# A change to a kernel

A Trainium2 kernel in Tile. Each change is traced through the code before it is run; then its result is given, and at the end why.

## The inputs

From the reference program:

~~~python
D_MODEL = 1024
BATCH = 1
SEQ = 256
DEPTH = 2
HEAD_DIM = 64
A_Q_HEADS = 8
A_KV_HEADS = 2
A_BLOCK = 128
WINDOW = 128
ROPE_THETA = 10000.0
B_HEADS = 8
GRID_W = 64
NA_MAX_KH = 8
NA_KW = 16
NA_QBLOCK_W = 16
NA_SPAN_W = 2 * NA_KW
A_Q_DIM = A_Q_HEADS * HEAD_DIM
A_KV_DIM = A_KV_HEADS * HEAD_DIM
B_DIM = B_HEADS * HEAD_DIM
ATTN_IN = A_Q_DIM + 2 * A_KV_DIM + 3 * B_DIM
ATTN_OUT = A_Q_DIM + B_DIM
SSM_D_INNER = 2 * D_MODEL
SSM_HEAD_DIM = 64
SSM_HEADS = SSM_D_INNER // SSM_HEAD_DIM
SSM_GROUPS = 8
SSM_STATE = 128
SSM_CONV = 5
SSM_CHUNK = 128
SSM_CONV_DIM = SSM_D_INNER + 2 * SSM_GROUPS * SSM_STATE
SSM_IN = SSM_D_INNER + SSM_CONV_DIM + 2 * SSM_HEADS
D_FF = 4 * D_MODEL
DN_ALPHA = (2 * DEPTH) ** 0.25
DN_BETA = (8 * DEPTH) ** -0.25
LN_EPS = 1e-5
RMS_EPS = 1e-5
NEG_INF = -1e30
N_ATTN_LAYERS = (DEPTH + 1) // 2
N_SSM_LAYERS = DEPTH // 2
MIX_WIDTH = D_MODEL
CONV_CH = MIX_WIDTH // 2
CONV_GROUPS = 8
CONV_K = 31
DIFF_WIDTH = MIX_WIDTH - CONV_CH
D_FF_2 = 2816
def setup_inputs(seed=0):
    out = dict(first_inputs(seed))
    for name, value in second_inputs(seed + 1).items():
        if name != "x":
            out[name + "_2"] = value
    return out
def setup_inputs(seed=0):
    import zlib
    import numpy as np
    out = dict(_drawn_inputs(seed))
    spreads = {}
    factors = {'attn_sink': 8.0,
     'attn_rpb': 8.0,
     'ssm_conv_b': 4.026,
     'ssm_D': 4.839,
     'ffn1_norm_2': 4.919,
     'mix_norm_2': 2.914,
     'conv_norm_2': 20.475,
     'q_norm_2': 6.886,
     'k_norm_2': 7.37,
     'lambda_q2_2': 6.746,
     'lambda_k2_2': 3.6,
     'subln_norm_2': 18.095,
     'ffn2_norm_2': 6.152,
     'conv_b_2': 5.845,
     'lambda_q1_2': 5.435}
    for name, (base, spread) in spreads.items():
        noise = np.random.default_rng([zlib.crc32(name.encode()), seed]).standard_normal(out[name].shape)
        drawn = base * np.exp(spread * noise) if base else spread * noise
        out[name] = __import__('jax').numpy.asarray(drawn.astype(out[name].dtype))
    for name, factor in factors.items():
        out[name] = (out[name] * factor).astype(out[name].dtype)
    return out
~~~

## The kernel

This version passes the check below. Parts that the changes do not touch are left out, as marked.

~~~python
import math
from contextlib import ExitStack
import numpy as np
import concourse.bass as bass
import concourse.tile as tile
from concourse import mybir
F32 = mybir.dt.float32
F32R = mybir.dt.float32r
AF = mybir.ActivationFunctionType
ALU = mybir.AluOpType
AX = mybir.AxisListType
PSUM = bass.MemoryType.PSUM
DRAM = bass.MemoryType.DRAM
T = 256
DM = 1024
KM = DM // 128
ALPHA = float(4 ** 0.25)
NEG = -1e30
DFF = 4096
DFF2 = 2816
ATTN_SCALE = 0.125
def dap(ap, offset, dims):
    return bass.AP(tensor=ap.tensor, offset=ap.offset + offset, ap=[list(d) for d in dims])
def row_bcast(ap, offset, n, parts=128):
    return dap(ap, offset, [[0, parts], [1, n]])
class Net:
    def __init__(self, tc, ctx, I, out):
        self.tc, self.nc, self.I, self.out = tc, tc.nc, I, out
        self.ctx = ctx
        pool = lambda **k: ctx.enter_context(tc.tile_pool(**k))
        self.const = pool(name="const", bufs=1)
        self.wst = pool(name="wst", bufs=3)
        self.wring = pool(name="wring", bufs=6)
        self.xp = pool(name="xp", bufs=1)
        self.hid = pool(name="hid", bufs=3)
        self.gv = pool(name="gv", bufs=3)
        self.sm = pool(name="sm", bufs=24)
        self.dram = pool(name="dram", bufs=1, space=DRAM)
        self.ps_acc = pool(name="ps_acc", bufs=4, space=PSUM)
        self.ps_up = pool(name="ps_up", bufs=2, space=PSUM)
        self.ps_tr = pool(name="ps_tr", bufs=2, space=PSUM)
        nc = self.nc
        self.ident = self.const.tile([128, 128], F32, name="ident")
        nc.gpsimd.dma_start(out=self.ident, in_=I["c_ident"])
        self.ones = self.const.tile([128, 128], F32, name="ones")
        nc.gpsimd.memset(self.ones, 1.0)
        self.neghalf = self.const.tile([128, 16], F32, name="neghalf")
        nc.gpsimd.memset(self.neghalf, -0.5)
        self.X = self.xp.tile([128, 2, DM], F32, name="X")
        self.xh = self.xp.tile([128, KM, T], F32R, name="xh")
        self.xl = self.xp.tile([128, KM, T], F32R, name="xl")
    def unit(self, srcs, a):
        nc = self.nc
        st = self.wst.tile([128, 2048], F32, tag="st", name="st")
# ... lines 55 to 61 left out
        half = a // 2
        res = []
        for i in range(2):
            h = self.wring.tile([128, 1024], F32R, tag="wh", name="wh")
            l = self.wring.tile([128, 1024], F32R, tag="wl", name="wl")
            hv = h[:, 0:half * b].rearrange("p (a b) -> p a b", a=half)
            lv = l[:, 0:half * b].rearrange("p (a b) -> p a b", a=half)
            s = v[:, i * half:(i + 1) * half, :]
            nc.scalar.copy(hv, s)
            nc.vector.tensor_tensor(lv, s, hv.bitcast(F32), op=ALU.subtract)
            for k in range(half):
                res.append((hv[:, k, :], lv[:, k, :]))
        return res
    def up_weights(self, segs):
        n = sum(w for _, _, w in segs)
        a = 8 if n <= 256 else 4
        ks = []
        for k0 in range(0, KM, a):
            srcs = [W[k0 * 128:(k0 + a) * 128, c:c + w].rearrange("(k p) c -> p k c", p=128) for W, c, w in segs]
            ks.append((k0, a, srcs))
        return n, ks
    def mm3(self, out, xh, xl, wh, wl, start, stop):
        mm = self.nc.tensor.matmul
        mm(out, xh, wh, start=start, stop=False)
        mm(out, xh, wl, start=False, stop=False)
        mm(out, xl, wh, start=False, stop=stop)
    def up(self, segs, t_outer=False, pool=None, tag="up"):
        n, ks = self.up_weights(segs)
        pool = pool or self.ps_up
        ps = [pool.tile([128, 512], F32, tag=tag, name=f"up{t}") for t in range(2)]
        def do(k, w, t):
            sl = slice(t * 128, (t + 1) * 128)
            self.mm3(ps[t][:, 0:n], self.xh[:, k, sl], self.xl[:, k, sl], w[0], w[1], k == 0, k == KM - 1)
        if t_outer:
            wk = []
            for k0, a, srcs in ks:
                wk += self.unit(srcs, a)
            for t in range(2):
                for k in range(KM):
                    do(k, wk[k], t)
        else:
            for k0, a, srcs in ks:
                for i, w in enumerate(self.unit(srcs, a)):
                    for t in range(2):
                        do(k0 + i, w, t)
        return ps
    def down_weights(self, W, k0):
        return self.unit([W[k0 * 128:(k0 + 2) * 128, :].rearrange("(k p) c -> p k c", p=128)], 2)
    def down_mm(self, acc, h, k, w, t, start, stop):
        sl = slice(t * 128, (t + 1) * 128)
        hh, hl = h[0][:, k, sl], h[1][:, k, sl]
        mm = self.nc.tensor.matmul
        c0, c1 = slice(0, 512), slice(512, 1024)
        mm(acc[t][0], hh, w[0][:, c0], start=start, stop=False)
        mm(acc[t][0], hh, w[1][:, c0], start=False, stop=False)
        mm(acc[t][1], hh, w[0][:, c1], start=start, stop=False)
        mm(acc[t][1], hh, w[1][:, c1], start=False, stop=False)
        mm(acc[t][0], hl, w[0][:, c0], start=False, stop=stop)
        mm(acc[t][1], hl, w[0][:, c1], start=False, stop=stop)
    def new_acc(self):
        return [[self.ps_acc.tile([128, 512], F32, tag="acc", name=f"acc{t}{c}") for c in range(2)] for t in range(2)]
    def down(self, acc, items, W, first, tail=None):
        for i in range(0, len(items), 2):
            ws = self.down_weights(W, items[i][2])
            for (h, k, wk), w in zip(items[i:i + 2], ws):
                for t in range(2):
                    self.down_mm(acc, h, k, w, t, first, False)
                first = False
    def down_tail(self, acc, items, W, first, finish):
        ws = []
        for i in range(0, len(items), 2):
            ws += self.down_weights(W, items[i][2])
        for t in range(2):
            for j, ((h, k, wk), w) in enumerate(zip(items, ws)):
                self.down_mm(acc, h, k, w, t, first and j == 0, j == len(items) - 1)
            finish(t)
    def split_T(self, src, n, dh, dl):
        nc = self.nc
        ps = self.ps_tr.tile([128, 512], F32, tag="tr", name="tr")
        for i in range(n):
            nc.tensor.transpose(ps[:, i * 128:(i + 1) * 128], src[:, i * 128:(i + 1) * 128], self.ident)
        v = ps[:, 0:n * 128].rearrange("p (a b) -> p a b", a=n)
        nc.scalar.copy(dh, v)
        nc.vector.tensor_tensor(dl, v, dh.bitcast(F32), op=ALU.subtract)
    def new_hid(self):
        hh = self.hid.tile([128, 4, T], F32R, tag="hh", name="hh")
        hl = self.hid.tile([128, 4, T], F32R, tag="hl", name="hl")
        return hh, hl
    def split_hid(self, h, src, n, t, k0=0):
        sl = slice(t * 128, (t + 1) * 128)
        self.split_T(src, n, h[0][:, k0:k0 + n, sl], h[1][:, k0:k0 + n, sl])
    def split_x(self, src, t, c):
        sl = slice(t * 128, (t + 1) * 128)
        self.split_T(src, 4, self.xh[:, 4 * c:4 * c + 4, sl], self.xl[:, 4 * c:4 * c + 4, sl])
    def load_row(self, ap, offset, n=DM, tag="g"):
        t = self.gv.tile([128, n], F32, tag=tag, name="gv")
        self.nc.gpsimd.dma_start(out=t, in_=row_bcast(ap, offset, n))
        return t
    def rsqrt(self, dst, src, eps):
        self.nc.vector.tensor_scalar(dst, src, eps, None, op0=ALU.add)
        self.pow_neg_half(dst)
    def pow_neg_half(self, dst):
        n = dst.shape[1]
        self.nc.gpsimd.tensor_tensor(dst, dst, self.neghalf[:, 0:n], op=ALU.pow)
    def post_ln(self, acc, g, b, transpose=True):
        nc = self.nc
        def finish(t):
            X = self.X
            st = self.sm.tile([128, 2, 6], F32, tag="tiny", name="bst")
            mv = self.sm.tile([128, 2], F32, tag="tiny", name="mv")
            rs = self.sm.tile([128, 1], F32, tag="tiny", name="rs")
            hv = [slice(0, 512), slice(512, 1024)]
            for c in range(2):
                nc.vector.scalar_tensor_tensor(X[:, t, hv[c]], X[:, t, hv[c]], ALPHA, acc[t][c], op0=ALU.mult, op1=ALU.add)
                nc.vector.bn_stats(st[:, c, :], X[:, t, hv[c]])
            nc.vector.bn_aggr(mv, st)
            self.rsqrt(rs, mv[:, 1:2], 1e-5)
            for c in range(2):
                x = X[:, t, hv[c]]
                nc.vector.scalar_tensor_tensor(x, x, mv[:, 0:1], g[:, hv[c]], op0=ALU.subtract, op1=ALU.mult)
                nc.vector.scalar_tensor_tensor(x, x, rs, b[:, hv[c]], op0=ALU.mult, op1=ALU.add)
                if transpose:
                    self.split_x(x, t, c)
        return finish
    def rms(self, t, g):
        nc = self.nc
        X = self.X
        ss = self.sm.tile([128, 2], F32, tag="tiny", name="ss")
        rs = self.sm.tile([128, 1], F32, tag="tiny", name="rs")
        for c in range(2):
            jk = self.sm.tile([128, 512], F32, tag="hn", bufs=2, name="jk")
            nc.scalar.activation(jk, X[:, t, c * 512:(c + 1) * 512], AF.Square, scale=1.0 / 32.0, accum_out=ss[:, c:c + 1])
        nc.vector.tensor_scalar(rs, ss[:, 0:1], ss[:, 1:2], 1e-6, op0=ALU.add, op1=ALU.add)
        self.pow_neg_half(rs)
        for c in range(2):
            sl = slice(c * 512, (c + 1) * 512)
            h = self.sm.tile([128, 512], F32, tag="hn", bufs=2, name="hn")
            nc.vector.scalar_tensor_tensor(h, X[:, t, sl], rs, g[:, sl], op0=ALU.mult, op1=ALU.mult)
            self.split_x(h, t, c)
    def residual_rms(self, acc, g, scale):
        nc = self.nc
        def finish(t):
            for c in range(2):
                x = self.X[:, t, c * 512:(c + 1) * 512]
                nc.vector.scalar_tensor_tensor(x, acc[t][c], scale, x, op0=ALU.mult, op1=ALU.add)
                if g is None:
                    self.nc.sync.dma_start(
                        out=self.out[0, t * 128:(t + 1) * 128, c * 512:(c + 1) * 512], in_=x)
            if g is not None:
                self.rms(t, g)
        return finish
    def mlp(self, W1, W2, finish_of):
        nc = self.nc
        NJ = DFF // 512
        acc = None
        hs = []
        with self.tc.tile_pool(name="mlp", bufs=2) as tp:
            for j in range(NJ):
                ps = self.up([(W1, j * 512, 512)], t_outer=(j == 0))
                h = self.new_hid()
                hs.append(h)
                for t in range(2):
                    r = tp.tile([128, 512], F32, tag="r", name="r")
                    s = tp.tile([128, 512], F32, tag="s", name="s")
# ... lines 226 to 228 left out
                if j == 0:
                    acc = self.new_acc()
                else:
                    self.down(acc, [(hs[j - 1], k, 4 * (j - 1) + k) for k in range(4)], W2, j == 1)
            self.down_tail(acc, [(hs[-1], k, 4 * (NJ - 1) + k) for k in range(4)], W2, False, finish_of(acc))
    def swiglu(self, Wg, Wu, Wd, finish_of):
        nc = self.nc
        chunks = [(c, min(512, DFF2 - c)) for c in range(0, DFF2, 512)]
        pend = []
        acc = None
        first = True
        with self.tc.tile_pool(name="ffn", bufs=2) as tp:
            for j, (c0, n) in enumerate(chunks):
                m = n // 128
                pg = self.up([(Wg, c0, n)], t_outer=(j == 0))
                sg = []
                for t in range(2):
                    s = tp.tile([128, 512], F32, tag=f"sg{t}", name="sg")
                    nc.scalar.activation(s[:, 0:n], pg[t][:, 0:n], AF.Silu)
                    sg.append(s)
                if pend:
                    self.down(acc, pend[:2], Wd, first)
                    first = False
                    pend = pend[2:]
                pu = self.up([(Wu, c0, n)])
                h = self.new_hid()
                for t in range(2):
                    s = sg[t][:, 0:n]
                    nc.vector.tensor_tensor(s, s, pu[t][:, 0:n], op=ALU.mult)
                    self.split_hid(h, s, m, t)
                if acc is None:
                    acc = self.new_acc()
                items = [(h, k, c0 // 128 + k) for k in range(m)]
# ... lines 262 to 268 left out
    def attn_prep(self, ap):
        nc, I = self.nc, self.I
        c = {}
        c["cos"] = ap.tile([128, 2, 32], F32, name="cos")
        c["sin"] = ap.tile([128, 2, 32], F32, name="sin")
        nc.gpsimd.dma_start(out=c["cos"], in_=I["c_cos"].rearrange("(t p) d -> p t d", p=128))
        nc.gpsimd.dma_start(out=c["sin"], in_=I["c_sin"].rearrange("(t p) d -> p t d", p=128))
        c["band"] = ap.tile([128, 2, T], F32, name="band")
        nc.gpsimd.dma_start(out=c["band"], in_=I["c_band"].rearrange("(t p) d -> p t d", p=128))
        c["sink"] = ap.tile([128, 8], F32, name="sink")
        nc.gpsimd.dma_start(out=c["sink"], in_=row_bcast(I["attn_sink"], 0, 8))
        c["nsink"] = ap.tile([128, 8], F32, name="nsink")
        nc.vector.tensor_scalar(c["nsink"], c["sink"], -1.0, None, op0=ALU.mult)
        n = 8 * 15 * 31
        sk = self.dram.tile([64, n], F32, name="rpb_skew")
        nc.gpsimd.dma_start(out=sk, in_=row_bcast(I["attn_rpb"], 0, n, 64))
        bt = ap.tile([128, 8, 6, 64], F32, name="rpb_bt")
# ... lines 286 to 291 left out
        nm = ap.tile([128, 64], F32, name="na_mask")
# ... lines 293 to 297 left out
    def transposes(self, dst, src, n, eng):
        nc = self.nc
        ps = self.ps_tr.tile([128, 512], F32, tag="tr", name="tr")
        for i in range(n):
            nc.tensor.transpose(ps[:, i * 128:(i + 1) * 128], src[:, i * 128:(i + 1) * 128], self.ident)
        eng(dst, ps[:, 0:n * 128].rearrange("p (a b) -> p a b", a=n))
    def rope(self, ap, c, ps, nh, t, outs):
# ... lines 305 to 308 left out
        m1 = ap.tile([128, nh, 2, 32], F32, tag="m1", bufs=1, name="m1")
        m2 = ap.tile([128, nh, 2, 32], F32, tag="m2", bufs=1, name="m2")
# ... lines 311 to 317 left out
    def softmax_pair(self, ap, t, a, j, q, k, bias, nmx, sums, nsink):
        nc = self.nc
        ps = self.ps_acc.tile([128, 2, T], F32, tag="acc", name="sc")
# ... lines 321 to 323 left out
        s = ap.tile([128, 2, T], F32, tag="s", bufs=3, name="s")
        nc.vector.scalar_tensor_tensor(s, ps, ATTN_SCALE, bias, op0=ALU.mult, op1=ALU.add)
        h2 = slice(4 * a + j, 4 * a + j + 3, 2)
        mx = self.sm.tile([128, 2], F32, tag="tiny", name="mx")
# ... lines 328 to 335 left out
        pt = ap.tile([128, 2, 2, 128], F32, tag="pt", bufs=8, name="pt")
# ... lines 337 to 339 left out
    def attn(self, finish_of):
        nc, I = self.nc, self.I
        W, Wo = I["attn_w_in"][0], I["attn_w_out"][0]
        with self.tc.tile_pool(name="attn", bufs=1) as ap:
            c = self.attn_prep(ap)
            qT = [ap.tile([128, 4, T], F32, name=f"qT{i}") for i in range(2)]
            kA = ap.tile([128, 2, T], F32, name="kA")
            kB = ap.tile([128, 4, T], F32, name="kB")
            vA = ap.tile([128, 2, 128], F32, name="vA")
            vB = ap.tile([128, 2, 512], F32, name="vB")
            def nat(name="nat"):
                return ap.tile([128, 512], F32, tag="nat", bufs=2, name=name)
# ... lines 352 to 363 left out
            def heads(t, part):
                nmx = self.sm.tile([128, 8], F32, tag="tiny", name="nmx")
                sums = self.sm.tile([128, 8], F32, tag="tiny", name="sums")
# ... lines 367 to 379 left out
                if part == 0:
                    es = self.sm.tile([128, 8], F32, tag="tiny", name="es")
# ... lines 382 to 384 left out
                rd = self.sm.tile([128, 8], F32, tag="tiny", name="rd")
                nc.vector.reciprocal(rd, sums)
                return pts, rd
            def pv(t, part, pts, rd, h, pool, tag):
                po = pool.tile([128, 8, 64], F32, tag=tag, name="po")
                for hd in range(8):
                    for kt in range(2):
                        v = vA[:, kt, (hd // 4) * 64:(hd // 4) * 64 + 64] if part == 0 else vB[:, kt, hd * 64:hd * 64 + 64]
                        nc.tensor.matmul(po[:, hd], pts[hd][:, kt], v, start=kt == 0, stop=kt == 1)
                on = nat("on")
                nc.vector.tensor_tensor(on.rearrange("p (h d) -> p h d", h=8), po,
                                        rd.unsqueeze(2).to_broadcast([128, 8, 64]), op=ALU.mult)
                self.split_hid(h, on, 4, t)
# ... lines 398 to 416 left out
    def ssm_prep(self, sp):
        nc, I = self.nc, self.I
        c = {}
        tri = sp.tile([128, 2, 128], F32, name="tri")
        nc.gpsimd.dma_start(out=tri, in_=I["c_tri"].rearrange("d p l -> p d l"))
        c["tri"] = tri
        for nm, src in (("dtb", "ssm_dt_bias"), ("an", "ssm_A_log")):
            c[nm] = sp.tile([128, 64], F32, name=nm)
            nc.gpsimd.dma_start(out=c[nm], in_=row_bcast(I[src], 0, 64))
        nc.scalar.activation(c["an"], c["an"], AF.Exp)
        c["D"] = sp.tile([128, 32], F32, name="Dsk")
        nc.gpsimd.dma_start(out=c["D"], in_=row_bcast(I["ssm_D"], 0, 32))
        cw = sp.tile([128, 32, 6], F32, name="scw")
        for q in range(4):
            n = sp.tile([6, 1024], F32, tag="ar", bufs=3, name="scwn")
# ... lines 432 to 434 left out
            ps = self.ps_tr.tile([128, 512], F32, tag="tr", name="scps")
# ... lines 436 to 440 left out
    def ssm_dt(self, sp, c, ps, off):
        nc = self.nc
        dt = sp.tile([128, 2, 64], F32, name="dt")
        c["dt"] = dt
        tmp = lambda nm: sp.tile([128, 128], F32, tag="E", bufs=5, name=nm)
# ... lines 446 to 460 left out
        a = sp.tile([128, 2, 64], F32, name="adt")
        nc.vector.scalar_tensor_tensor(a, dt, -1.0, c["an"].unsqueeze(1).to_broadcast([128, 2, 64]),
                                       op0=ALU.mult, op1=ALU.mult)
        aT = self.ps_tr.tile([64, 2, 2, 128], F32, tag="tr", name="aT")
# ... lines 465 to 467 left out
        ar = sp.tile([64, 2, 128], F32, name="arow64")
        nc.vector.tensor_copy(ar[0:32], aT[0:32, 0])
        nc.vector.tensor_copy(ar[32:64], aT[32:64, 1])
        c["adram"] = self.dram.tile([64, T], F32, name="a_rows")
        nc.gpsimd.dma_start(out=c["adram"], in_=ar.rearrange("h t l -> h (t l)"))
        ac = self.ps_tr.tile([128, 4, 64], F32, tag="tr", name="acps")
# ... lines 474 to 476 left out
        acol = sp.tile([128, 4, 64], F32, name="acol")
        nc.scalar.copy(acol, ac)
        xc = sp.tile([128, 64], F32, name="xcol")
# ... lines 480 to 483 left out
    def ssm_conv(self, sp, c, nats, col, ct, out):
        nc = self.nc
        ps = self.ps_tr.tile([128, 2, T], F32, tag="tr", name="cvps")
# ... lines 487 to 489 left out
        x = sp.tile([128, 2, T], F32, tag="cin", bufs=2, name="cin")
# ... lines 491 to 500 left out
    def ssm(self, finish_of):
        nc, I = self.nc, self.I
        W, Wo = I["ssm_w_in"][0], I["ssm_w_out"][0]
        with self.tc.tile_pool(name="ssm", bufs=1) as sp:
# ... lines 505 to 507 left out
            def nats_of(ps, n):
                r = []
                for t in range(2):
                    x = sp.tile([128, 512], F32, tag=f"nat{t}", bufs=1, name="nat")
                    nc.scalar.copy(x[:, 0:n], ps[t][:, 0:n])
                    r.append(x)
                return r
            def cb(g0, B, C):
                for i in range(2):
                    ps = self.ps_tr.tile([128, 4, 128], F32, tag="tr", name="cbps")
                    for s in range(2):
                        nc.tensor.matmul(ps[:, 2 * s:2 * s + 2], B[:, i, s * 128:(s + 1) * 128], C[:, i], start=True, stop=True)
                    m = sp.tile([128, 2, 3, 128], F32, tag="cbm", bufs=2, name="cbm")
                    for d in range(2):
                        nc.vector.tensor_tensor(m[:, d, 0:2], ps[:, 0:4:3], c["tri"][:, d:d + 1].to_broadcast([128, 2, 128]),
                                                op=ALU.mult)
                        nc.scalar.copy(m[:, d, 2], ps[:, 1 + d])
                    cbm[g0 + i] = m
            def bc(g0):
                B = sp.tile([128, 2, T], F32, tag="Bt", name="Bt")
                C = sp.tile([128, 2, T], F32, tag="Ct", name="Ct")
# ... lines 529 to 540 left out
            def decay(g):
                Ms = {}
                for d in range(2):
                    ar = sp.tile([128, 4, T], F32, tag="ar", bufs=3, name="ar")
                    h0 = 32 * d + 4 * g
                    nc.gpsimd.dma_start(out=ar, in_=row_bcast(c["adram"][:, :], h0 * T, 4 * T).rearrange("p (h l) -> p h l", h=4))
                    for u in range(2):
                        E = sp.tile([128, 2, 3, 128], F32, tag="E", bufs=5, name="E")
                        for i in range(2):
                            h = 2 * u + i
                            for b, (lt, sc) in enumerate(((0, c["acol"][:, 0]), (1, c["acol"][:, 1]), (1 - d, c["xcol"]))):
                                nc.vector.tensor_scalar(E[:, i, b], ar[:, h, lt * 128:(lt + 1) * 128],
                                                        sc[:, h0 + h:h0 + h + 1], 0.0, op0=ALU.subtract, op1=ALU.min)
                        nc.scalar.activation(E, E, AF.Exp)
                        Ms[d, u] = E
                return Ms
            def group(g, hid, k0):
                ps = self.up([(W, 2048 + 256 * g, 256), (W, 256 * g, 256)])
                nat = nats_of(ps, 256)
                sz = sp.tile([128, 2, 256], F32, tag="sz", bufs=2, name="sz")
                for t in range(2):
                    nc.scalar.activation(sz[:, t], ps[t][:, 256:512], AF.Silu)
                xc = sp.tile([128, 2, T], F32, tag="xc", bufs=2, name="xc")
                self.ssm_conv(sp, c, nat, 0, 2 * g, xc)
                Ms = decay(g)
                for d in range(2):
                    for u in range(2):
                        E = Ms[d, u].rearrange("p h b l -> p h (b l)")
                        nc.vector.tensor_tensor(E, E, cbm[g][:, d].rearrange("p b l -> p (b l)").unsqueeze(1).to_broadcast([128, 2, 384]),
                                                op=ALU.mult)
                px = self.ps_tr.tile([128, 2, 256], F32, tag="tr", name="xnps")
                for t in range(2):
                    for i in range(2):
                        nc.tensor.transpose(px[:, t, i * 128:(i + 1) * 128], xc[:, i, t * 128:(t + 1) * 128], self.ident)
                xd = []
                pxv = px.rearrange("p t (h d) -> p t h d", h=4)
                for d in range(2):
                    x = sp.tile([128, 2, 4, 64], F32, tag=f"xd{d}", bufs=1, name="xd")
# ... lines 579 to 581 left out
                xD = sp.tile([128, 2, 4, 64], F32, tag="xD", bufs=1, name="xD")
                nc.vector.tensor_tensor(xD, pxv, c["D"][:, 4 * g:4 * g + 4].unsqueeze(1).unsqueeze(3).to_broadcast([128, 2, 4, 64]), op=ALU.mult)
                py = self.ps_tr.tile([128, 2, 4, 64], F32, tag="tr", name="yps")
                for h in range(4):
                    for l in range(2):
                        todo = [(0, l, l), (1, l, l), (1 - l, 2, 1 - l)]
                        for j, (d, b, s) in enumerate(todo):
                            nc.tensor.matmul(py[:, l, h], Ms[d, h // 2][:, h % 2, b], xd[d][:, s, h], start=j == 0, stop=j == 2)
                y = sp.tile([128, 2, 256], F32, tag="y", bufs=1, name="y")
                nc.vector.tensor_tensor(y, py.rearrange("p t h d -> p t (h d)"), xD.rearrange("p t h d -> p t (h d)"), op=ALU.add)
                nc.vector.tensor_tensor(y, y, sz, op=ALU.mult)
                ss = self.sm.tile([128, 2], F32, tag="tiny", name="yss")
                for t in range(2):
                    nc.scalar.activation(sz[:, t], y[:, t], AF.Square, scale=1.0 / 16.0, accum_out=ss[:, t:t + 1])
                nc.vector.tensor_scalar(ss, ss, 1e-5, None, op0=ALU.add)
                self.pow_neg_half(ss)
                nw = sp.tile([128, 256], F32, tag="nw", bufs=2, name="nw")
# ... lines 599 to 601 left out
                pt = self.ps_tr.tile([128, 2, T], F32, tag="tr", name="ytps")
                for i in range(2):
                    for t in range(2):
                        nc.tensor.transpose(pt[:, i, t * 128:(t + 1) * 128], y[:, t, i * 128:(i + 1) * 128], self.ident)
                dh, dl = hid[0][:, k0:k0 + 2], hid[1][:, k0:k0 + 2]
                nc.scalar.copy(dh, pt)
                nc.vector.tensor_tensor(dl, pt, dh.bitcast(F32), op=ALU.subtract)
            pend = None
            acc = None
            for p in range(4):
                g0 = order[2 * p]
                bc(g0)
                if pend is not None:
                    if acc is None:
                        acc = self.new_acc()
                    self.down(acc, pend, Wo, p == 1)
                h = self.new_hid()
                group(g0, h, 0)
                group(g0 + 1, h, 2)
                pend = [(h, k, 2 * g0 + k) for k in range(4)]
            self.down_tail(acc, pend, Wo, False, finish_of(acc))
    def diff_prep(self):
        nc, I = self.nc, self.I
        pool = self.ctx.enter_context(self.tc.tile_pool(name="diffc", bufs=1))
        bt = pool.tile([128, 4, T], F32, name="t5_bt")
        self.t5 = bt
        with self.tc.tile_pool(name="t5", bufs=1) as p:
            rb = p.tile([33, 4], F32, name="rb")
            nc.gpsimd.memset(rb[32:33], NEG)
            nc.gpsimd.dma_start(out=rb[0:32], in_=I["rel_bias_2"])
            rbb = p.tile([33, 4, 128], F32, name="rbb")
            nc.gpsimd.tensor_copy(rbb, rb.unsqueeze(2).to_broadcast([33, 4, 128]))
            oh = p.tile([33, 384], F32, name="oh")
            nc.gpsimd.dma_start(out=oh, in_=I["c_t5"])
            tab = p.tile([128, 4, 384], F32, name="tab")
            for h in range(4):
                ps = self.ps_tr.tile([128, 512], F32, tag="tr", name="t5ps")
                nc.tensor.matmul(ps[:, 0:384], rbb[:, h], oh, start=True, stop=True)
                nc.scalar.copy(tab[:, h], ps[:, 0:384])
            sk = self.dram.tile([128, 1536], F32, name="t5_skew")
            nc.gpsimd.dma_start(out=sk, in_=tab.rearrange("p h j -> p (h j)"))
            nc.gpsimd.dma_start(out=bt, in_=dap(sk[:, :], 128, [[1535, 128], [384, 4], [1, T]]))
        self.lam = []
        for l in range(2):
            lv = pool.tile([128, 4, 64], F32, name=f"lv{l}")
            for i, nm in enumerate(("q1", "k1", "q2", "k2")):
                nc.gpsimd.dma_start(out=lv[:, i], in_=row_bcast(I[f"lambda_{nm}_2"], l * 64, 64))
            pr = pool.tile([128, 2, 64], F32, name=f"lp{l}")
            nc.vector.tensor_tensor(pr, lv[:, 0:4:2], lv[:, 1:4:2], op=ALU.mult)
            e = pool.tile([128, 2], F32, name=f"le{l}")
            nc.vector.tensor_reduce(e, pr, axis=AX.X, op=ALU.add)
            nc.scalar.activation(e, e, AF.Exp)
            nl = pool.tile([128, 1], F32, name=f"nl{l}")
            li = 0.8 - 0.6 * math.exp(-0.3 * l)
            nc.vector.tensor_scalar(nl, e[:, 1:2], e[:, 0:1], -li, op0=ALU.subtract, op1=ALU.add)
            sub = pool.tile([128, 128], F32, name=f"sub{l}")
            nc.gpsimd.dma_start(out=sub, in_=row_bcast(I["subln_norm_2"], l * 128, 128))
            nc.vector.tensor_scalar(sub, sub, 1.0 - li, None, op0=ALU.mult)
            cw = pool.tile([33, 512], F32, name=f"cwn{l}")
# ... lines 661 to 663 left out
            ps = self.ps_tr.tile([128, 512], F32, tag="tr", name="cps")
            for i in range(4):
                nc.tensor.transpose(ps[:, 33 * i:33 * i + 33], cw[:, i * 128:(i + 1) * 128], self.ident[0:33, 0:33])
            cT = pool.tile([128, 4, 33], F32, name=f"cT{l}")
            nc.scalar.copy(cT.rearrange("p a b -> p (a b)"), ps[:, 0:132])
            qkT = pool.tile([128, 2], F32, name=f"qkT{l}")
            for i, nm in enumerate(("q_norm_2", "k_norm_2")):
                for r in range(2):
                    nc.gpsimd.dma_start(out=qkT[64 * r:64 * r + 64, i:i + 1],
                                        in_=I[nm][l:l + 1].rearrange("a b -> b a"))
            self.lam.append((nl, sub, qkT, cT))
    def diff(self, l, finish_of):
        nc, I = self.nc, self.I
        W, Wo = I["w_in_2"][l], I["w_out_2"][l]
        nl, sub, qkT, cT = self.lam[l]
        with self.tc.tile_pool(name="diff", bufs=1) as dp:
            ut = dp.tile([128, 4, 30 + T], F32, name="ut")
            nc.gpsimd.memset(ut[:, :, 0:30], 0.0)
            y = dp.tile([128, 4, T], F32, name="y")
            qT = dp.tile([128, 4, T], F32, name="qTd")
            kT = dp.tile([128, 4, T], F32, name="kTd")
            v = dp.tile([128, 2, 512], F32, name="vd")
            def nat(name="nat"):
                return dp.tile([128, 512], F32, tag="nat", bufs=3, name=name)
            ps = self.up([(W, 512, 512)], t_outer=True)
            sg = []
            for t in range(2):
                s = nat("sg")
                nc.scalar.activation(s, ps[t], AF.Sigmoid)
                sg.append(s)
            ps = self.up([(W, 0, 512)])
            for t in range(2):
                nc.vector.tensor_tensor(sg[t], sg[t], ps[t], op=ALU.mult)
                self.transposes(ut[:, :, 30 + t * 128:30 + (t + 1) * 128], sg[t], 4, nc.scalar.copy)
            for d, col, i in ((qT, 1024, 0), (kT, 1536, 1)):
                ps = self.up([(W, col, 512)])
                for t in range(2):
                    n = nat()
                    r = self.sm.tile([128, 8], F32, tag="tiny", name="qr")
                    nc.scalar.activation(n, ps[t], AF.Square)
                    nc.vector.tensor_reduce(r, n.rearrange("p (h d) -> p h d", h=8), axis=AX.X, op=ALU.add)
                    nc.vector.tensor_scalar(r, r, 1.0 / 64.0, 1e-6, op0=ALU.mult, op1=ALU.add)
                    self.pow_neg_half(r)
                    nc.vector.tensor_tensor(n.rearrange("p (h d) -> p h d", h=8), ps[t].rearrange("p (h d) -> p h d", h=8),
# ... lines 708 to 710 left out
            def heads(t):
                kn = 128 * (t + 1)
                nmx = self.sm.tile([128, 2, 4], F32, tag="tiny", name="dnmx")
                sums = self.sm.tile([128, 2, 4], F32, tag="tiny", name="dsums")
                es = {}
                for a in range(2):
                    for m in range(2):
                        sc = self.ps_acc.tile([128, 2, T], F32, tag="acc", name="sc")
                        pr = slice(64 * m, 64 * m + 64)
                        for u in range(2):
                            nc.tensor.matmul(sc[:, u, 0:kn], qT[pr, 2 * a + u, t * 128:(t + 1) * 128],
                                             kT[pr, 2 * a + u, 0:kn], start=True, stop=True)
                        s = dp.tile([128, 2, T], F32, tag="s", bufs=5, name="s")
                        sv = s[:, :, 0:kn]
                        nc.vector.scalar_tensor_tensor(sv, sc[:, :, 0:kn], ATTN_SCALE, self.t5[:, 2 * a:2 * a + 2, T - kn:T],
                                                       op0=ALU.mult, op1=ALU.add)
                        mx = nmx[:, m, 2 * a:2 * a + 2]
                        nc.vector.tensor_reduce(mx, sv, axis=AX.X, op=ALU.max)
# ... lines 729 to 734 left out
                rd = self.sm.tile([128, 2, 4], F32, tag="tiny", name="drd")
                nc.vector.reciprocal(rd, sums)
                cc = self.sm.tile([128, 4], F32, tag="tiny", name="dcc")
                nc.vector.scalar_tensor_tensor(cc, sums[:, 0], nl, rd[:, 1], op0=ALU.mult, op1=ALU.mult)
                pts = []
                for a in range(2):
                    e0, e1 = es[a, 0], es[a, 1]
                    for u in range(2):
                        h = 2 * a + u
                        nc.vector.scalar_tensor_tensor(e0[:, u, 0:kn], e1[:, u, 0:kn], cc[:, h:h + 1], e0[:, u, 0:kn],
                                                       op0=ALU.mult, op1=ALU.add)
                    pt = dp.tile([128, 2, t + 1, 128], F32, tag=f"pt{t}", bufs=2, name="pt")
                    pst = self.ps_tr.tile([128, 2, t + 1, 128], F32, tag="tr", name="ptps")
                    for u in range(2):
                        for kt in range(t + 1):
                            nc.tensor.transpose(pst[:, u, kt], e0[:, u, kt * 128:(kt + 1) * 128], self.ident)
                    (nc.scalar.copy if a else nc.vector.tensor_copy)(pt, pst)
                    pts.append(pt)
                return pts, rd
            hc, hd = self.new_hid(), self.new_hid()
            hs = [heads(t) for t in range(2)]
            ps = self.up([(W, 2048, 512)])
            for t in range(2):
                nc.scalar.copy(v[:, t], ps[t])
            for t in range(2):
                pts, rd = hs[t]
                po = self.ps_up.tile([128, 4, 128], F32, tag="up", name="po")
                for h in range(4):
                    for kt in range(t + 1):
                        nc.tensor.matmul(po[:, h], pts[h // 2][:, h % 2, kt], v[:, kt, h * 128:(h + 1) * 128],
                                         start=kt == 0, stop=kt == t)
                n = nat("on")
                ss = self.sm.tile([128, 4], F32, tag="tiny", name="dss")
                for h in range(4):
                    hs_ = slice(h * 128, (h + 1) * 128)
                    nc.scalar.activation(n[:, hs_], po[:, h], AF.Square, scale=rd[:, 0, h:h + 1], accum_out=ss[:, h:h + 1])
                nc.vector.tensor_scalar(ss, ss, 1.0 / 128.0, 1e-6, op0=ALU.mult, op1=ALU.add)
                self.pow_neg_half(ss)
                nc.vector.tensor_tensor(ss, ss, rd[:, 0], op=ALU.mult)
                for h in range(4):
                    hs_ = slice(h * 128, (h + 1) * 128)
                    nc.vector.scalar_tensor_tensor(n[:, hs_], po[:, h], ss[:, h:h + 1], sub, op0=ALU.mult, op1=ALU.mult)
                self.split_hid(hd, n, 4, t)
            acc = self.new_acc()
            self.down(acc, [(hd, k, 4 + k) for k in range(4)], Wo, True)
            sq = dp.tile([128, 4, T], F32, name="sq")
            for i in range(4):
                nc.vector.tensor_scalar(y[:, i], ut[:, i, 0:T], cT[:, i, 0:1], cT[:, i, 31:32], op0=ALU.mult, op1=ALU.add)
            for k in range(1, 31):
                for i in range(4):
                    nc.vector.scalar_tensor_tensor(y[:, i], ut[:, i, k:k + T], cT[:, i, k:k + 1], y[:, i],
                                                   op0=ALU.mult, op1=ALU.add)
            for i in range(4):
                nc.scalar.activation(sq[:, i], y[:, i], AF.Square)
            ms = self.ps_up.tile([128, 2], F32, tag="up", name="ms")
            rs = self.ps_up.tile([128, T], F32, tag="up", name="crs")
            for t in range(2):
                sl = slice(t * 128, (t + 1) * 128)
                for i in range(4):
                    nc.tensor.matmul(ms[:, t:t + 1], sq[:, i, sl], self.ones[:, 0:1], start=i == 0, stop=i == 3)
            r = self.sm.tile([128, 2], F32, tag="tiny", name="cr")
            nc.vector.tensor_scalar(r, ms, 1.0 / 512.0, 1e-6, op0=ALU.mult, op1=ALU.add)
            self.pow_neg_half(r)
            for t in range(2):
                sl = slice(t * 128, (t + 1) * 128)
                dg = dp.tile([128, 128], F32, tag="dg", bufs=2, name="dg")
                nc.vector.tensor_scalar(dg, self.ident, r[:, t:t + 1], None, op0=ALU.mult)
                nc.tensor.matmul(rs[:, sl], self.ones, dg, start=True, stop=True)
            for i in range(4):
                nc.vector.scalar_tensor_tensor(y[:, i], y[:, i], cT[:, i, 32:33], rs, op0=ALU.mult, op1=ALU.mult)
                nc.scalar.activation(y[:, i], y[:, i], AF.Silu)
                nc.scalar.copy(hc[0][:, i], y[:, i])
                nc.vector.tensor_tensor(hc[1][:, i], y[:, i], hc[0][:, i].bitcast(F32), op=ALU.subtract)
            self.down_tail(acc, [(hc, k, k) for k in range(4)], Wo, False, finish_of(acc))
    def load_x(self):
        nc = self.nc
        for t in range(2):
            for c in range(2):
                nc.sync.dma_start(out=self.X[:, t, c * 512:(c + 1) * 512],
                                  in_=self.I["x"][0, t * 128:(t + 1) * 128, c * 512:(c + 1) * 512])
    def first_T(self):
        for t in range(2):
            for c in range(2):
                self.split_x(self.X[:, t, c * 512:(c + 1) * 512], t, c)
    def run(self, stages):
        I = self.I
        self.load_x()
        for si, s in enumerate(stages):
            kind, l = s
            if kind in ("ffn1", "diff") and not hasattr(self, "t5"):
                self.diff_prep()
            nxt = stages[si + 1] if si + 1 < len(stages) else None
            def gamma(s):
                if s is None:
                    return None
                name = {"ffn1": "ffn1_norm_2", "ffn2": "ffn2_norm_2", "diff": "mix_norm_2"}.get(s[0])
                return self.load_row(I[name], s[1] * DM) if name else None
            if si == 0:
                if kind in ("ffn1", "ffn2", "diff"):
                    g = gamma(s)
                    for t in range(2):
                        self.rms(t, g)
                else:
                    self.first_T()
            g_next = gamma(nxt)
            if kind in ("attn", "ssm"):
                g, b = self.load_row(I["ln1_g"], l * DM), self.load_row(I["ln1_b"], l * DM)
                f = self.attn if kind == "attn" else self.ssm
                base = lambda acc: self.post_ln(acc, g, b, transpose=nxt is not None)
                def fin(acc):
                    p = base(acc)
                    def both(t):
                        p(t)
                        if nxt is None:
                            self.nc.sync.dma_start(out=self.out[0, t * 128:(t + 1) * 128, :], in_=self.X[:, t, :])
                    return both
                f(fin)
            elif kind == "mlp":
                g, b = self.load_row(I["ln2_g"], l * DM), self.load_row(I["ln2_b"], l * DM)
                def fin(acc):
                    f = self.post_ln(acc, g, b, transpose=nxt is not None and g_next is None)
                    def both(t):
                        f(t)
                        if g_next is not None:
                            self.rms(t, g_next)
                        if nxt is None:
                            self.nc.sync.dma_start(out=self.out[0, t * 128:(t + 1) * 128, :], in_=self.X[:, t, :])
                    return both
                self.mlp(I["mlp_w1"][l], I["mlp_w2"][l], fin)
            elif kind == "diff":
# ... lines 865 to 868 left out
def consts():
# ... lines 870 to 881 left out
    bucket = np.where(np.arange(384) > 256, 32, bucket)
    return {
        "c_tri": np.stack([np.triu(np.ones((128, 128), np.float32)), np.tril(np.ones((128, 128), np.float32))]),
        "c_t5": (np.arange(33)[:, None] == bucket[None, :]).astype(np.float32),
# ... lines 886 to 891 left out
STAGES = [("attn", 0), ("mlp", 0), ("ssm", 1), ("mlp", 1),
          ("ffn1", 0), ("diff", 0), ("ffn2", 0), ("ffn1", 1), ("diff", 1), ("ffn2", 1)]
_INS = [
# ... lines 895 to 901 left out
def build(tc, I, out, stages=STAGES):
    with ExitStack() as ctx:
        net = Net(tc, ctx, I, out)
        net.run(stages)
def kernel(**inputs):
    import concourse.bacc as bacc
    from concourse.bass_utils import run_bass_kernel_spmd
    nc = bacc.Bacc("TRN2", target_bir_lowering=False, num_devices=1)
    arrays = {f"in_{n}": np.ascontiguousarray(inputs[n]) for n in _INS}
    arrays.update({f"in_{n}": a for n, a in consts().items()})
    I = {k[3:]: nc.dram_tensor(k, a.shape, mybir.dt.from_np(a.dtype), kind="ExternalInput").ap() for k, a in arrays.items()}
    out = nc.dram_tensor("out", (1, T, DM), F32, kind="ExternalOutput").ap()
    with tile.TileContext(nc) as tc:
        build(tc, I, out)
    r = run_bass_kernel_spmd(nc, [arrays], core_ids=[0])
    return r.results[0]["out"]
~~~

## The check

Each version is built for the chip and then run in the instruction-level simulator with its race detector on. The run must end, and the outputs must be finite and agree with the reference within bounds. A version can fail by a data race, a semaphore race, a deadlock, NaN or inf, wrong values, a read of memory that it has not written, or a refusal by the build. The simulator fills memory that was never written with NaN and refuses most reads of bytes that still belong to an earlier tile. Tile gives a tile its slot at its first write; tiles of one tag take their slots in the order in which the code first writes them, while other ready work may be reordered; a deadlock over slots is found when the kernel is built. The race detector takes semaphore waits and drains, with what follows from them, as order. Queue order serves between TensorE's matmuls and transposes, except in the row-tile case below; on another engine it does not order a compute instruction's write after an earlier compute instruction's read, whatever the distance. It also counts as data races, when nothing orders them, two engines on one PSUM bank and 32-partition quadrant, reads included; two matmuls from different row tiles of one tiling mode into one bank and quadrant; and two Pool instructions in which different Q7 cores both read or both write the same 16 partitions, the cores being counted from each operand's start partition. A wait on an engine's compute instruction covers its earlier compute instructions. Most reads of SBUF or PSUM bytes last written under another tensor's name are refused, padding included.

## Change 1, to the kernel above

~~~diff
--- before.py
+++ after.py
@@ -27,6 +27,8 @@
     def __init__(self, tc, ctx, I, out):
         self.tc, self.nc, self.I, self.out = tc, tc.nc, I, out
         self.ctx = ctx
+        self.pool_lo, self.npiece = 0, 0
+        self.first_pool = None
         pool = lambda **k: ctx.enter_context(tc.tile_pool(**k))
         self.const = pool(name="const", bufs=1)
         self.wst = pool(name="wst", bufs=3)
@@ -68,7 +70,9 @@
             lv = l[:, 0:half * b].rearrange("p (a b) -> p a b", a=half)
             s = v[:, i * half:(i + 1) * half, :]
             nc.scalar.copy(hv, s)
-            nc.vector.tensor_tensor(lv, s, hv.bitcast(F32), op=ALU.subtract)
+            self.npiece += 1
+            eng = nc.gpsimd if self.pool_lo and self.npiece % self.pool_lo == 0 else nc.vector
+            eng.tensor_tensor(lv, s, hv.bitcast(F32), op=ALU.subtract)
             for k in range(half):
                 res.append((hv[:, k, :], lv[:, k, :]))
         return res
@@ -88,6 +92,9 @@
     def up(self, segs, t_outer=False, pool=None, tag="up"):
         n, ks = self.up_weights(segs)
         pool = pool or self.ps_up
+        if self.first_pool is not None:
+            pool, tag = self.first_pool
+            self.first_pool = None
         ps = [pool.tile([128, 512], F32, tag=tag, name=f"up{t}") for t in range(2)]
         def do(k, w, t):
             sl = slice(t * 128, (t + 1) * 128)
@@ -118,7 +125,10 @@
         mm(acc[t][1], hh, w[1][:, c1], start=False, stop=False)
         mm(acc[t][0], hl, w[0][:, c0], start=False, stop=stop)
         mm(acc[t][1], hl, w[0][:, c1], start=False, stop=stop)
-    def new_acc(self):
+    def new_acc(self, mixed=False):
+        if mixed:
+            return [[self.ps_acc.tile([128, 512], F32, tag="acc", name=f"acc0{c}") for c in range(2)],
+                    [self.ps_up.tile([128, 512], F32, tag="up", name=f"acc1{c}") for c in range(2)]]
         return [[self.ps_acc.tile([128, 512], F32, tag="acc", name=f"acc{t}{c}") for c in range(2)] for t in range(2)]
     def down(self, acc, items, W, first, tail=None):
         for i in range(0, len(items), 2):
@@ -677,8 +687,7 @@
         W, Wo = I["w_in_2"][l], I["w_out_2"][l]
         nl, sub, qkT, cT = self.lam[l]
         with self.tc.tile_pool(name="diff", bufs=1) as dp:
-            ut = dp.tile([128, 4, 30 + T], F32, name="ut")
-            nc.gpsimd.memset(ut[:, :, 0:30], 0.0)
+            ut = [self.ps_acc.tile([128, 2, T], F32, tag="acc", name="ut") for _ in range(2)]
             y = dp.tile([128, 4, T], F32, name="y")
             qT = dp.tile([128, 4, T], F32, name="qTd")
             kT = dp.tile([128, 4, T], F32, name="kTd")
@@ -694,7 +703,9 @@
             ps = self.up([(W, 0, 512)])
             for t in range(2):
                 nc.vector.tensor_tensor(sg[t], sg[t], ps[t], op=ALU.mult)
-                self.transposes(ut[:, :, 30 + t * 128:30 + (t + 1) * 128], sg[t], 4, nc.scalar.copy)
+                for i in range(4):
+                    nc.tensor.transpose(ut[i // 2][:, i % 2, t * 128:(t + 1) * 128], sg[t][:, i * 128:(i + 1) * 128], self.ident)
+            self.pool_lo = 3
             for d, col, i in ((qT, 1024, 0), (kT, 1536, 1)):
                 ps = self.up([(W, col, 512)])
                 for t in range(2):
@@ -775,15 +786,18 @@
                     hs_ = slice(h * 128, (h + 1) * 128)
                     nc.vector.scalar_tensor_tensor(n[:, hs_], po[:, h], ss[:, h:h + 1], sub, op0=ALU.mult, op1=ALU.mult)
                 self.split_hid(hd, n, 4, t)
-            acc = self.new_acc()
+            acc = self.new_acc(True)
             self.down(acc, [(hd, k, 4 + k) for k in range(4)], Wo, True)
             sq = dp.tile([128, 4, T], F32, name="sq")
-            for i in range(4):
-                nc.vector.tensor_scalar(y[:, i], ut[:, i, 0:T], cT[:, i, 0:1], cT[:, i, 31:32], op0=ALU.mult, op1=ALU.add)
-            for k in range(1, 31):
+            for k in range(30, -1, -1):
+                o = 30 - k
                 for i in range(4):
-                    nc.vector.scalar_tensor_tensor(y[:, i], ut[:, i, k:k + T], cT[:, i, k:k + 1], y[:, i],
-                                                   op0=ALU.mult, op1=ALU.add)
+                    u = ut[i // 2][:, i % 2]
+                    if o == 0:
+                        nc.vector.tensor_scalar(y[:, i], u, cT[:, i, k:k + 1], cT[:, i, 31:32], op0=ALU.mult, op1=ALU.add)
+                    else:
+                        nc.vector.scalar_tensor_tensor(y[:, i, o:], u[:, 0:T - o], cT[:, i, k:k + 1], y[:, i, o:],
+                                                       op0=ALU.mult, op1=ALU.add)
             for i in range(4):
                 nc.scalar.activation(sq[:, i], y[:, i], AF.Square)
             ms = self.ps_up.tile([128, 2], F32, tag="up", name="ms")
@@ -805,7 +819,9 @@
                 nc.scalar.activation(y[:, i], y[:, i], AF.Silu)
                 nc.scalar.copy(hc[0][:, i], y[:, i])
                 nc.vector.tensor_tensor(hc[1][:, i], y[:, i], hc[0][:, i].bitcast(F32), op=ALU.subtract)
+            self.first_pool = (self.ps_acc, "acc")
             self.down_tail(acc, [(hc, k, k) for k in range(4)], Wo, False, finish_of(acc))
+            self.pool_lo = 0
     def load_x(self):
         nc = self.nc
         for t in range(2):
~~~

### Trace

1. The hunks, in order.
   - `__init__`: adds `pool_lo`, `npiece` and `first_pool`; no memory is touched.
   - `unit`: every `pool_lo`-th low half of a weight piece is subtracted on GpSimd instead of VectorE (SBUF tags `st`, `wh`, `wl`).
   - `up`: the first call after `first_pool` is set takes its two tiles from that pool and tag.
   - `new_acc(mixed)`: row tile 0 goes in `ps_acc`/`acc` (2 tiles), row tile 1 in `ps_up`/`up` (2 tiles).
   - `diff`, `ut`: an SBUF tile with 30 columns of zero padding becomes two PSUM tiles `[128, 2, T]`, tag `acc`; the memset goes.
   - `diff`, transposes: written straight into `ut`, with no copy; `pool_lo = 3`.
   - `diff`, accumulator: `new_acc(True)`; the taps run from k=30 down to 0 over shrinking ranges of `y`.
   - `diff`, end: `first_pool = (ps_acc, "acc")` before `down_tail`, then `pool_lo = 0`.

2. `unit` on GpSimd. The operands are `lv` (F32R, SBUF), `s` (a view `v` whose definition is left out; the staging tile `st` is in SBUF) and `hv.bitcast(F32)` (SBUF). None is in PSUM, so GpSimd's lack of a PSUM port does not matter. With `npiece` counting globally and `pool_lo` 3, pieces numbered 3m go to GpSimd. All three operands start at the same partition, so core k serves the same 16 partitions of each. Reading `hv` after `nc.scalar.copy` is a cross-engine dependency that Tile tracks. Closed.

3. `ut` in PSUM: size and first write. `[128, 2, 256]` F32 is 2 KiB per partition, one bank. Tag `acc` has 4 slots of one bank each. The first write is `nc.tensor.transpose(ut[i // 2][:, i % 2, ...])`: i=0,1 go to `ut[0]`, i=2,3 to `ut[1]`, at columns 0..127 for t=0 and 128..255 for t=1. After t=1 all 512 columns of both banks are written. The previous stage's accumulators hold the tag until their `finish`; `X` and `xh` come from that same finish, so those slots become free before `ut` needs them. A PE transpose of fp32 overwrites its own columns, and nothing accumulates there. Closed.

4. Does `heads` still fit in `acc`? `ut` holds 2 of 4 slots until the last tap. Each `sc` tile takes one of the remaining 2, is read by `scalar_tensor_tensor` into SBUF `s`, and can be released. Lines 729 to 734 are left out, but the printed use of `sc` ends at the bias add. Eight `sc` tiles rotate over two slots with no dependence on `ut`. That is slower, but it makes progress.

5. Tap arithmetic. The old form was y[l] += pad[l+k]·c[k] with pad[30+m] = x[m], so l+k−30 = l−o with o = 30−k. The new form is `y[:, i, o:]` += `u[:, 0:T - o]`·c[k].
   - First trip, k=30, o=0: `tensor_scalar` writes all 256 columns with bias c[31].
   - Middle trip, k=15, o=15: y[15:256] from u[0:241].
   - Last trip, k=0, o=30: y[30:256] from u[0:226], 226 columns each.
   
   The missing head contributed zeros before, so the values agree. One tensor input is in PSUM (`u`) and one in SBUF (`y`), within the limit of one PSUM tensor input that the Trainium skill's PSUM page gives VectorE. Input and output of `y` coincide exactly. The removed memset leaves no reader of padding.

6. Slots of tag `up` through `diff`. `ps_up` has `bufs=2`. The first writes, in code order near the end, are:
   - the two V projection tiles from `self.up([(W, 2048, 512)])`, read by `nc.scalar.copy(v[:, t], ps[t])`, then free;
   - `po` for t=0 and `po` for t=1, freed after the normalisation writes `n`;
   - `acc10` and `acc11` from `new_acc(True)`, first written by `self.down(acc, [(hd, k, 4 + k) ...], Wo, True)`;
   - `ms`, then `crs`, both still `self.ps_up.tile(..., tag="up", ...)`; the diff leaves those lines alone.
   
   After `down`, `acc10` and `acc11` occupy both slots of `up`, and `acc00` and `acc01` occupy the two `acc` slots left by `ut`.

7. When can `acc10` or `acc11` be released? Their later accessors are the `down_mm` calls for t=1 inside `down_tail(acc, [(hc, k, k) ...])` and then `finish(1)`, where `residual_rms` reads `acc[t][c]`. A tile is released after all its accessors. The t=1 matmuls read `hc[0]` and `hc[1]`.

8. What does `hc` need? `nc.scalar.copy(hc[0][:, i], y[:, i])` follows the Silu of `y`, which follows `scalar_tensor_tensor(y[:, i], y[:, i], cT[:, i, 32:33], rs, ...)`. So `hc` needs `rs` (`crs`). `rs` is written by `nc.tensor.matmul(rs[:, sl], self.ones, dg, ...)`; `dg` is the identity scaled by `r`, and `r` comes from `ms`. So `hc` needs both `ms` and `crs`, and each needs a slot of tag `up`.

9. Can `ms` get a slot first? Its data, `sq`, depends only on `ut` and `cT`, not on `acc`, so the taps may run early. But tiles of one tag are first written in code order, and `acc10` and `acc11` precede `ms`. Their first matmuls need only `hd` and `Wo`, so nothing holds them back, and they take the two slots.
   
   Once the taps end, `ut`'s two `acc` slots are free, but `ms` and `crs` name `ps_up`, a different pool, and cannot use them. The cycle is: `ms` waits for the release of `acc10`; `acc10` waits for `finish(1)`; that waits for the `hc` matmuls; those wait for `rs`; that waits for `ms`. In the old code the four accumulators sat in `ps_acc`, and `up` was free for `ms` and `crs`.

10. Could `finish(0)` break the cycle? It frees only the `ps_acc` tiles, and it too needs `hc`. No printed line releases an `up` slot earlier.

11. Remaining place: `first_pool`. `down_tail` calls no `up`, so the first consumer is the next stage, `ffn2`. It would take two `acc` slots, of which `ut`'s two are already free. That redirection suits accumulators kept in `ps_up` until their finish, but it does nothing for `ms` and `crs`.

12. Weighing. The GpSimd subtract, PSUM `ut`, tap order and `sc` rotation all close. The slot cycle on tag `up` in the first `diff` stage follows from the printed order of first writes and does not depend on the schedule, so it is certain. It should appear while the kernel is built, before any value is computed. The forecast is a deadlock over the two slots of `up`.

Verdict before the run: it deadlocks (chance of passing: 3 in 100).

### Result

The version deadlocked.

~~~text
DeadlockException: Deadlock detected!
Tile gv_11778 (needed by I-11779, InstDMACopy from kernel.py::168) is waiting for a slot of tag 'g' of pool 'gv' (bufs=3); all of that tag's slots are held by gv_10390, gv_8038, gv_9002.
Tile ms_8842 (needed by I-8844, InstMatmult from kernel.py::808) is waiting for a slot of tag 'up' of pool 'ps_up' (bufs=2); all of that tag's slots are held by acc10_8643, acc11_8644.
Tile wh_9021 (needed by I-9023, InstTensorCopy from kernel.py::72) is waiting for a slot of tag 'wh' (without tag= or offset=, a tile's tag is its name) of pool 'wring' (bufs=6); all of that tag's slots are held by wh_8879, wh_8883, wh_8889, wh_8893, wh_9011, wh_9015.
Tile st_9175 (needed by I-9176, InstDMACopy from kernel.py::62) is waiting for a slot of tag 'st' (without tag= or offset=, a tile's tag is its name) of pool 'wst' (bufs=3); all of that tag's slots are held by st_9019, st_9083, st_9117.
If the tiles on a line above must be live at the same time, raise bufs= for their tag or give some of them another tag.
  line 930, in kernel: with tile.TileContext(nc) as tc:
~~~

## Trying a fix

Step 9 found this cycle. The `up` line of the message is it: `ms_8842` waits while `acc10_8643` and `acc11_8644` hold both slots. `ms` and `crs` need slots that free before `finish(1)`; `ut`'s two `acc` slots do, after the taps that `sq` already needs.

~~~diff
--- before.py
+++ after.py
@@ -801,6 +801,6 @@
             for i in range(4):
                 nc.scalar.activation(sq[:, i], y[:, i], AF.Square)
-            ms = self.ps_up.tile([128, 2], F32, tag="up", name="ms")
-            rs = self.ps_up.tile([128, T], F32, tag="up", name="crs")
+            ms = self.ps_acc.tile([128, 2], F32, tag="acc", name="ms")
+            rs = self.ps_acc.tile([128, T], F32, tag="acc", name="crs")
             for t in range(2):
                 sl = slice(t * 128, (t + 1) * 128)
~~~

`acc00` and `acc01` keep two `acc` slots; `ms` and `crs` follow the two `ut` tiles in the others, and both end before `hc` is complete. The next stage's first `up` pair can then take those slots, and PSUM stays at 4 + 2 + 2 banks. Remaining risk is a fault the build failure hid, such as a race or a refusal around the GpSimd subtract with its F32R output. That weighs little. Chance of passing: 88 in 100.

The patched version passed the check.

The run confirms that with `ms` and `crs` in `acc` the build finishes and the check passes; nothing ran on a chip. The patch cures the fault and undoes no part of the change. It makes the next stage's first pair reuse slots that `ms` and `crs` have left, but that pair needs `xh` from `finish` anyway. By the printed lines tag `tr` could hold `ms` and `crs` too. No hunk was tested alone.

## Why change 1 failed

Tile gives a slot at a tile's first write and keeps code order within a tag, so a tile is stuck when the holders of every slot can be released only after work that needs it. Before the change all four accumulators sat in `ps_acc`, which left `up` free for `ms` and `crs`. The message's lines on `gv`, `wh` and `st` are likely blocked behind this wait.

On a chip. The build stops while the instructions are being ordered, so no program exists and nothing reaches a chip.

The trace in hindsight. Steps 6 to 9 decided it and hold.

Recounted: eight `sc` tiles (four per t), 226 columns at o=30, four `acc` slots split between `ut` and `acc00`/`acc01`; all hold.

Step 2 rested on the left-out definition of `v`, and step 7 took `residual_rms` as the finish of `diff`, whose caller lines are left out; the cycle needs neither, because the t=1 matmuls of `down_tail` already read `hc` and write `acc10` and `acc11`, which cannot be released before them.

The patched version keeps the GpSimd subtraction, `ut` in PSUM, the mixed accumulators, the tap order and `first_pool`, so together these parts pass the check.

To carry over. When tiles that stay live across a computation move to another tag, count the slots they leave there, list every later tile of that tag, and check whether one that finds no free slot must be produced before the moved tiles can be finished and released.
